# A change to a kernel

A Trainium2 kernel in raw Bass. Each change is traced through the code before it is run; then its result is given, and at the end why.

## The inputs

From the reference program:

~~~python
D_MODEL = 1024
BATCH = 1
SEQ = 512
DEPTH = 2
GRID_W = 64
Q_BLOCK = 128
HEAD_DIM = 64
EPS = 1e-6
A_HEADS = 8
A_KV_HEADS = 2
A_GROUP = A_HEADS // A_KV_HEADS
A_WIDTH = A_HEADS * HEAD_DIM
A_KV_WIDTH = A_KV_HEADS * HEAD_DIM
ROPE_THETA = 10000.0
B_WIDTH = D_MODEL // 2
B_GROUPS = 8
CONV_WIDTH = 31
EVEN_IN = A_WIDTH + 2 * A_KV_WIDTH + 2 * B_WIDTH
EVEN_MIX = A_WIDTH + B_WIDTH
C_HEADS = 8
C_HEAD_DIM = D_MODEL // (2 * C_HEADS)
C_WIDTH = 2 * C_HEADS * C_HEAD_DIM
ODD_IN = 3 * C_WIDTH
REL_BUCKETS = 32
REL_MAX_DIST = 128
MOE_GROUPS = 4
MOE_PER_GROUP = 8
MOE_EXPERTS = MOE_GROUPS * MOE_PER_GROUP
MOE_TOPK = 2
MOE_HIDDEN = 512
MOE_BLOCK = 128
N_EVEN = (DEPTH + 1) // 2
N_ODD = DEPTH // 2
kernel_name = 'hybrid_gqa_conformer_diffattn_hmoe_encoder'
_drawn_inputs = setup_inputs
def setup_inputs(seed: int = 0) -> dict:
    key = jax.random.key(seed)
    ks = jax.random.split(key, 32)
    f32 = jnp.float32
    def nrm(k, shape, scale):
        return jax.random.normal(k, shape, f32) * scale
    def gain(k, shape):
        return 1.0 + 0.02 * jax.random.normal(k, shape, f32)
    D = D_MODEL
    return {
        'x': jax.random.normal(ks[0], (BATCH, SEQ, D), f32),
        'norm_mix': gain(ks[1], (DEPTH, D)),
        'norm_ffn': gain(ks[2], (DEPTH, D)),
        'norm_final': gain(ks[3], (D,)),
        'ev_w_in': nrm(ks[4], (N_EVEN, D, EVEN_IN), D ** -0.5),
        'ev_q_norm': gain(ks[5], (N_EVEN, HEAD_DIM)),
        'ev_k_norm': gain(ks[6], (N_EVEN, HEAD_DIM)),
        'ev_conv_w': nrm(ks[7], (N_EVEN, CONV_WIDTH, B_WIDTH), CONV_WIDTH ** -0.5),
        'ev_conv_b': nrm(ks[8], (N_EVEN, B_WIDTH), 0.02),
        'ev_gn_g': gain(ks[9], (N_EVEN, B_WIDTH)),
        'ev_gn_b': nrm(ks[10], (N_EVEN, B_WIDTH), 0.02),
        'ev_w_out': nrm(ks[11], (N_EVEN, EVEN_MIX, D), EVEN_MIX ** -0.5),
        'od_w_in': nrm(ks[12], (N_ODD, D, ODD_IN), D ** -0.5),
        'od_lam_q1': nrm(ks[13], (N_ODD, C_HEAD_DIM), 0.1),
        'od_lam_k1': nrm(ks[14], (N_ODD, C_HEAD_DIM), 0.1),
        'od_lam_q2': nrm(ks[15], (N_ODD, C_HEAD_DIM), 0.1),
        'od_lam_k2': nrm(ks[16], (N_ODD, C_HEAD_DIM), 0.1),
        'od_subln': gain(ks[17], (N_ODD, 2 * C_HEAD_DIM)),
        'od_w_out': nrm(ks[18], (N_ODD, C_WIDTH, D), C_WIDTH ** -0.5),
        'rel_bias': nrm(ks[19], (REL_BUCKETS, C_HEADS), 0.5),
        'moe_w_group': nrm(ks[20], (DEPTH, D, MOE_GROUPS), D ** -0.5),
        'moe_b_group': nrm(ks[21], (DEPTH, MOE_GROUPS), 0.01),
        'moe_w_expert': nrm(ks[22], (DEPTH, D, MOE_EXPERTS), D ** -0.5),
        'moe_b_expert': nrm(ks[23], (DEPTH, MOE_EXPERTS), 0.01),
        'moe_w1': nrm(ks[24], (DEPTH, MOE_EXPERTS, D, MOE_HIDDEN), D ** -0.5),
        'moe_w3': nrm(ks[25], (DEPTH, MOE_EXPERTS, D, MOE_HIDDEN), D ** -0.5),
        'moe_w2': nrm(ks[26], (DEPTH, MOE_EXPERTS, MOE_HIDDEN, D), MOE_HIDDEN ** -0.5),
    }
def setup_inputs(seed=0):
    import zlib
    import numpy as np
    out = dict(_drawn_inputs(seed))
    spreads = {}
    factors = {'norm_final': 9.07,
     'ev_q_norm': 5.047,
     'ev_k_norm': 4.614,
     'moe_b_group': 15.189,
     'od_subln': 3.725,
     'moe_b_expert': 2.721}
    for name, (base, spread) in spreads.items():
        noise = np.random.default_rng([zlib.crc32(name.encode()), seed]).standard_normal(out[name].shape)
        drawn = base * np.exp(spread * noise) if base else spread * noise
        out[name] = __import__('jax').numpy.asarray(drawn.astype(out[name].dtype))
    for name, factor in factors.items():
        out[name] = (out[name] * factor).astype(out[name].dtype)
    return out
~~~

## The kernel

This version passes the check below. Parts that the changes do not touch are left out, as marked.

~~~python
import math
P = 128
T, D = 512, 1024
TT, KD = T // P, D // P
DEPTH = 2
HD = 64
A_HEADS, A_KV = 8, 2
A_HEADS_PER_KV = A_HEADS // A_KV
CONV_W = 31
C_HEADS = 8
NG, NPG, NE = 4, 8, 32
FH = 512
FK = FH // P
HH = FH // 2
SLOT = 64
NBLK = NE + 2 * T // SLOT
RING = 3
LAM_INIT = 0.8 - 0.6 * math.exp(-0.3 * 1)
NB_L0, NB_L1 = 6, 8
REL = 1024
RB_W = T + 3 * P
C_COLS = {}
# ... lines 23 to 28 left out
C_W = _at
P_COLS = {}
# ... lines 31 to 36 left out
P_W = _at
def build(nc, x, consts, params, bucket, norm_final, ev_w_in, ev_w_out, od_w_in, od_w_out, w1, w3, w2, out):
# ... lines 39 to 43 left out
    ALU, ACT, AX = mybir.AluOpType, mybir.ActivationFunctionType, mybir.AxisListType.X
    ctx = ExitStack()
    with ctx:
# ... lines 47 to 49 left out
            def __init__(self, at, size):
                self.at, self.end = at, at + size
            def take(self, name, shape, dt=F32):
                n = size_of[dt]
                for s in shape[1:]:
                    n *= s
                n = (n + 31) // 32 * 32
                t = nc.alloc_sbuf_tensor_at(name, shape, dt, offset=self.at)
                self.at += n
                assert self.at <= self.end, name
                return t
        KB = 1024
        ctx.enter_context(nc.sbuf_tensor("arena", [P, (nc.sbuf_usable_end - base) // 4 - 64], F32))
# ... lines 63 to 69 left out
        X = keep.take("X", [P, TT, D])
        CT = keep.take("CT", [P, C_W])
        PR = keep.take("PR", [P, P_W])
# ... lines 73 to 75 left out
        def cst(name):
            a, w = C_COLS[name]
            return CT[:, a:a + w]
        def par(name):
            a, w = P_COLS[name]
            return PR[:, a:a + w]
        rows = Region(rows_at, 16 * KB)
        HN = rows.take("HN", [P, TT, D])
        PT = Region(rows_at, 16 * KB).take("PT", [P, 2, TT, T])
# ... lines 85 to 98 left out
            W2.append(ring.take(f"w2_{s}", [P, FK, D]))
        hTf = Region(ring_at + 128 * KB, 16 * KB).take("hTf", [P, KD, T])
        YG = Region(ring_at + 96 * KB, 32 * KB).take("YG", [P, 2 * TT, D])
        gfin = Region(ring_at, 4 * KB).take("gfin", [P, D])
        m0 = Region(ring_at + 32 * KB, 112 * KB)
        hi0, lo0 = m0.take("hi0", [P, KD, T], F32R), m0.take("lo0", [P, KD, T], F32R)
        raw0 = m0.take("raw0", [P, 2, 4, 512])
        whi0, wlo0 = m0.take("whi0", [P, 4, 512], F32R), m0.take("wlo0", [P, 4, 512], F32R)
        zqk = m0.take("zqk", [P, TT, 640])
        v0 = m0.take("v0", [P, TT, P])
        sg0 = m0.take("sg0", [P, 4, T])
        hpad = m0.take("hpad", [P, 4, T + CONV_W - 1])
        kvT = sg0[:, 0:2, :]
        ctmp = Region(ring_at + 96 * KB, 8 * KB).take("ctmp", [P, 4, T])
        qT0 = m0.take("qT0", [P, 4, T])
        kz0 = m0.take("kz0", [P, A_KV, 2, T])
        m1 = Region(ring_at, 144 * KB)
        raw1 = m1.take("raw1", [P, 2, 4, 512])
        whi1, wlo1 = m1.take("whi1", [P, 4, 512], F32R), m1.take("wlo1", [P, 4, 512], F32R)
        hi1, lo1 = m1.take("hi1", [P, KD, T], F32R), m1.take("lo1", [P, KD, T], F32R)
        qT1 = m1.take("qT1", [P, 8, T])
        kT1 = m1.take("kT1", [P, 8, T])
        v1 = m1.take("v1", [P, TT, D])
        kz1 = m1.take("kz1", [P, 2, 2, T])
        Wb = m1.take("Wb", [P, 2, RB_W])
        Pm = m1.take("Pm", [P, 2, 2, T])
        osb = m1.take("osb", [P, 3, T])
        tl = Region(tail_at, tail_size)
        bkt = tl.take("bkt", [32, REL])
        line = tl.take("line", [8, REL])
        tl = Region(tail_at, tail_size)
# ... lines 130 to 135 left out
        slotsel = tl.take("slotsel", [P, 8, SLOT])
        blksel = tl.take("blksel", [P, 8, NBLK + 1])
        sm = Region(small_at, 8 * KB)
        mx = sm.take("mx", [P, 64])
# ... lines 140 to 158 left out
        OH = sm.take("OH", [P, TT, 2, NE])
# ... lines 160 to 166 left out
        sloti = keep2.take("sloti", [P, 8], U32)
        idxI = keep2.take("idxI", [SLOT, NBLK + 1], U32)
        icol = keep2.take("icol", [SLOT, 1], U32)
        icol2 = keep2.take("icol2", [P, 1])
# ... lines 171 to 175 left out
        B = [ctx.enter_context(nc.psum_tensor(f"bank{i}", [P, 512], F32)) for i in range(8)]
        hn_dram = [nc.dram_tensor(f"hn_dram{l}", (T, D), F32, kind="Internal").ap() for l in range(DEPTH)]
        y_dram = [nc.dram_tensor(f"y_dram{l}", (NBLK * SLOT, D), F32, kind="Internal").ap() for l in range(DEPTH)]
        skew_dram = nc.dram_tensor("skew_dram", (8, P, REL), F32, kind="Internal").ap()
        def sem(name):
            return ctx.enter_context(nc.semaphore(name))
# ... lines 182 to 184 left out
        s_sq, s_rstd, s_hn, s_htps, s_hi, s_lo = (sem(n) for n in ("s_sq", "s_rstd", "s_hn", "s_htps", "s_hi", "s_lo"))
# ... lines 186 to 188 left out
        s_gfree = [sem("s_gfree0"), sem("s_gfree1")]
        s_tab, s_tab2, s_zero0, s_conv, s_convd = sem("s_tab"), sem("s_tab2"), sem("s_zero0"), sem("s_conv"), sem("s_convd")
        s_kvT, s_kvtr = sem("s_kvT"), sem("s_kvtr")
        s_cprod, s_cadd, s_convp = sem("s_cprod"), sem("s_cadd"), sem("s_convp")
# ... lines 193 to 208 left out
        s_hfa, s_hfd = sem("s_hfa"), sem("s_hfd")
        s_oln, s_orms = sem("s_oln"), sem("s_orms")
        s_mix = [sem("s_mix0"), sem("s_mix1")]
        def sems2(name):
            return [sem(f"{name}_{l}") for l in range(DEPTH)]
        s_hnst, s_lgps, s_lgT, s_lgtr, s_rt, s_M, s_gexp, s_rank, s_cnt, s_nb, s_bst, s_sel, s_idx, s_tabs = (
            sem(n) for n in ("s_hnst", "s_lgps", "s_lgT", "s_lgtr", "s_rt", "s_M", "s_gexp", "s_rank", "s_cnt", "s_nb", "s_bst",
                             "s_sel", "s_idx", "s_tabs"))
        s_w13 = [[sem(f"s_w13_{l}_{s}") for s in range(RING)] for l in range(DEPTH)]
        s_w2 = [[sem(f"s_w2_{l}_{s}") for s in range(RING)] for l in range(DEPTH)]
        s_icol, s_xg, s_xtr, s_xT, s_g1, s_sg, s_h, s_htr, s_hT, s_g2, s_yev, s_yst = (
            sems2(n) for n in ("s_icol", "s_xg", "s_xtr", "s_xT", "s_g1", "s_sg", "s_h", "s_htr", "s_hT", "s_g2", "s_yev", "s_yst"))
        s_mv = sems2("s_mv")
        s_yg = [sem(f"s_yg_{j}") for j in range(2 * TT)]
        s_all = sem("s_all")
        s_mo = sems2("s_mo")
        s_out, s_cbf, s_y0 = sem("s_out"), sem("s_cbf"), sem("s_y0")
        ev_in, ev_out = ev_w_in[0], ev_w_out[0]
        od_in, od_out = od_w_in[0], od_w_out[0]
# ... lines 228 to 231 left out
        FEATURE_MAJOR = {1, 2, 3, 6, 7, 8, 9}
        def stage(G):
            return (raw0, whi0, wlo0) if G < NB_L0 else (raw1, whi1, wlo1)
        def load_group(sp, G):
            raw = stage(G)[0]
            w, col, width = groups[G]
            for half in range(2):
                c = 2 * G + half
                if c >= 2:
                    sp.wait_ge(s_ulo, 4 * (c - 1))
                sp.dma_start(raw[:, c % 2, :, 0:width],
                             w[half * 512:half * 512 + 512, col:col + width].rearrange("(k p) n -> p k n", p=P)
                             ).then_inc(s_raw[c % 2], 16)
        def split_hi(act, G, k):
            raw, whi, _ = stage(G)
            w = groups[G][2]
            u, c = 8 * G + k, 2 * G + k // 4
            act.wait_ge(s_raw[c % 2], 16 * (c // 2 + 1))
            if k >= 4:
                act.wait_ge(s_used, 7 * G + k - 3)
            elif G >= 1 and k < 3:
                act.wait_ge(s_used, 7 * (G - 1) + k + 5)
            elif G >= 1:
                act.wait_ge(s_gdone, 4 * G)
            act.activation(whi[:, u % 4, 0:w], raw[:, c % 2, k % 4, 0:w], ACT.Copy).then_inc(s_uhi, 1)
        def split_lo(dve, G, k):
            raw, whi, wlo = stage(G)
            w = groups[G][2]
            u, c = 8 * G + k, 2 * G + k // 4
            dve.wait_ge(s_uhi, u + 1)
            dve.tensor_tensor(wlo[:, u % 4, 0:w], raw[:, c % 2, k % 4, 0:w],
                              whi[:, u % 4, 0:w].bitcast(F32), ALU.subtract).then_inc(s_ulo, 1)
        def dense(pe, G, hi, lo, after=None, chunk=None):
# ... lines 265 to 290 left out
        def swapped_halves(ap):
            return ap.rearrange("p (h two s) -> p h two s", two=2, s=16)
        def bcast(ap, n):
            return ap.unsqueeze(2).broadcast_to([ap.shape[0], ap.shape[1], n])
        conv_w = par("convw").rearrange("p (c w) -> p c w", c=4)
        DVE_CHUNKS = 2
# ... lines 297 to 299 left out
        def load_bias(eng, h):
            src = bass.AP(skew_dram.tensor, h * P * REL + P - 1, [[REL - 1, P], [1, RB_W]])
            eng.dma_start(Wb[:, h % 2, :], src).then_inc(s_wb[h % 2], 16)
        @block.sync
        def _(sp):
# ... lines 305 to 309 left out
            sp.wait_ge(s_line, 2)
            sp.dma_start(skew_dram, line[:, :].unsqueeze(1).broadcast_to([8, P, REL])).then_inc(s_line_st, 16)
            load_group(sp, 1)
            def load_w13(l, s, e):
                src = slice(e, e + 1) if isinstance(e, int) else bass.ds(e, 1)
                for j, w in enumerate((w1, w3)):
                    sp.dma_start(W13[s][:, j, :, :], w[l, src].rearrange("e (k p) f -> p (e k) f", p=P)
                                 ).then_inc(s_w13[l][s], 16)
            def load_w2(l, s, e):
                src = slice(e, e + 1) if isinstance(e, int) else bass.ds(e, 1)
                sp.dma_start(W2[s][:, :, :], w2[l, src].rearrange("e (k p) d -> p (e k) d", p=P)
                             ).then_inc(s_w2[l][s], 16)
            for l in range(DEPTH):
# ... lines 323 to 327 left out
                else:
                    tot = sp.snap(sp.value_load(blkI[0:1, NE:NE + 1], min_val=NE, max_val=NBLK))
                    sp.wait_ge(s_g2[0], tot)
                    for G in range(NB_L0, NB_L0 + NB_L1 - 1):
                        load_group(sp, G)
                        if G == NB_L0 + 1:
                            sp.wait_ge(s_rstd, 3)
                            sp.wait_ge(s_line_st, 16)
                            for h in range(2):
                                load_bias(sp, h)
                    for h in range(2, C_HEADS):
                        sp.wait_ge(s_mx[1], 8 * (h - 1))
                        load_bias(sp, h)
                    load_group(sp, NB_L0 + NB_L1 - 1)
                sp.wait_ge(s_gdone, 4 * (NB_L0 if l == 0 else NB_L0 + NB_L1))
                if l == 1:
                    load_w13(1, 0, 0)
                load_w2(l, 0, 0)
                load_w13(l, 1, 1)
                sp.wait_ge(s_hnst, 16 * l + 16)
                load_w2(l, 1, 1)
                load_w13(l, 2, 2)
                sp.wait_ge(s_lgps, l + 1)
                sp.wait_ge(s_xg[l], 16)
                load_w2(l, 2, 2)
                sp.wait_ge(s_bst, 2 * l + 2)
                def refill(s, e):
                    done = sp.snap(sp.value_load(blkI[0:1, slice(e - 2, e - 1) if isinstance(e, int) else bass.ds(e - 2, 1)],
                                                 min_val=1, max_val=NBLK))
                    sp.wait_ge(s_g1[l], done * 2)
                    load_w13(l, s, e)
                    sp.wait_ge(s_g2[l], done)
                    load_w2(l, s, e)
                with sp.Fori(1, NE // RING) as i:
                    for s in range(RING):
                        refill(s, sp.snap(i * RING + s))
                for e in range(NE // RING * RING, NE):
                    refill(e % RING, e)
            tot = sp.snap(sp.value_load(blkI[0:1, NE:NE + 1], min_val=NE, max_val=NBLK))
            sp.wait_ge(s_g2[1], tot)
            sp.dma_start(gfin[:, :], norm_final.rearrange("(a d) -> a d", a=1).broadcast_to([P, D])).then_inc(s_gfin, 16)
            sp.wait_ge(s_out, 16 * TT)
        @block.tensor
        def _(pe):
# ... lines 372 to 378 left out
            def transposes(i, after=None):
                for k in range(KD):
                    for t in range(TT):
                        if k == 0:
                            pe.wait_ge(s_hn, TT * i + t + 1)
                        last = pe.transpose(B[k][:, t * P:t * P + P], HN[:, t, k * P:k * P + P], ident)
                    last.then_inc(s_htps, 1)
                    if after and k in after:
                        after[k]()
            def mixer0():
                transposes(0)
                pe.wait_ge(s_lo, KD)
                def kv_transposes():
                    for j in range(2):
                        pe.wait_ge(s_kvT, j + 1)
                        for t in range(TT):
                            last = pe.transpose(B[6 + j][:, t * P:t * P + P], kvT[:, j, t * P:t * P + P], ident)
                        last.then_inc(s_kvtr, 1)
# ... lines 397 to 406 left out
                N = A_HEADS * TT
                for n in range(N + 4):
                    if n < N:
                        h, qt = n // TT, n % TT
                        if n >= 2:
                            pe.wait_ge(s_exp[0], n - 1)
                        pe.matmul(B[n % 2][:, :], qT0[:, h // 2, qt * P:qt * P + P], kz0[:, h // A_HEADS_PER_KV, h % 2, :],
                                  start=True, stop=True).then_inc(s_s[0], 1)
                    m = n - 2
# ... lines 416 to 433 left out
                def group_mean(c):
                    if c < DVE_CHUNKS:
                        pe.wait_ge(s_convd, c + 1)
                    else:
                        pe.wait_ge(s_convp, c - DVE_CHUNKS + 1)
                    if c >= 1:
                        pe.wait_ge(s_gcen, c)
                    pe.matmul(B[6][:, :], cst("blk64"), sg0[:, c, :], start=True, stop=True).then_inc(s_gmean, 1)
                def group_variance(c):
                    pe.wait_ge(s_gsq, c + 1)
                    if c >= 1:
                        pe.wait_ge(s_grs, c)
                    pe.matmul(B[7][:, :], cst("blk64"), P0[:, c % 2, :], start=True, stop=True).then_inc(s_gvar, 1)
                    if c < 3:
                        group_mean(c + 1)
# ... lines 449 to 451 left out
            def mixer1():
# ... lines 453 to 458 left out
                def mean_squares(h):
                    pe.wait_ge(s_osq, h + 1)
                    if h >= 1:
                        pe.wait_ge(s_ors, h)
                    pe.matmul(B[7][:, :], cst("mean128"), osq[:, :], start=True, stop=True).then_inc(s_ms, 1)
                N = C_HEADS * TT
# ... lines 465 to 495 left out
            def router(l):
                w = par("wr").rearrange("p (l k n) -> p l k n", l=DEPTH, k=KD)
                def logits(k):
                    pe.wait_ge(s_hfa if k % 2 else s_hfd, KD // 2 * l + k // 2 + 1)
                    return pe.matmul(B[0][0:NG + NE, :], w[:, l, k, :], hTf[:, k, :], start=k == 0, stop=k == KD - 1)
                transposes(2 * l + 1, {k: (lambda k=k: logits(k - 2)) for k in range(2, KD)})
                logits(KD - 2)
                logits(KD - 1).then_inc(s_lgps, 1)
                pe.wait_ge(s_lgT, l + 1)
                for t in range(TT):
                    last = pe.transpose(B[1][:, t * 64:t * 64 + NG + NE], logT[:, t * P:t * P + P], ident[0:NG + NE, 0:NG + NE])
                last.then_inc(s_lgtr, 1)
                pe.wait_ge(s_M, l + 1)
                pe.wait_ge(s_cbf, 3)
                for t in range(TT):
                    for u in range(t + 1):
                        last = pe.matmul(B[2][:, t * NE:t * NE + NE], cbf[:, 0 if u == t else 1, :], Mb[:, u, :],
                                         start=u == 0, stop=u == t)
                last.then_inc(s_rank, 1)
                for t in range(TT):
                    last = pe.matmul(B[3][0:NE, 0:1], Mb[:, t, :], cbf[:, 1, 0:1], start=t == 0, stop=t == TT - 1)
                last.then_inc(s_cnt, 1)
                pe.wait_ge(s_nb, l + 1)
                pe.matmul(B[4][:, 0:NE + 1], nbb[:, :], cbf[0:NE, 2, 0:NE + 1], start=True, stop=True).then_inc(s_cnt, 1)
                pe.wait_ge(s_sel, l + 1)
                for j in range(8):
                    last = pe.matmul(B[5][0:SLOT, 0:NBLK + 1], slotsel[:, j, :], blksel[:, j, :], start=j == 0, stop=j == 7)
                last.then_inc(s_idx, 1)
            def experts(l):
                pe.wait_ge(s_tabs, l + 1)
                def row_transposes():
                    pe.transpose(B[0][:, 0:P], xg2[:, 0:P], ident)
                    for k in range(1, KD):
                        last = pe.transpose(B[0][:, k * SLOT:k * SLOT + SLOT], xg[:, k * P:k * P + P], ident[0:SLOT, 0:SLOT])
                    return last
                def hidden_transposes(c):
                    bank = B[(2, 5)[c]]
                    pe.transpose(bank[:, 0:P], hh2[:, 2 * c * P:2 * c * P + P], ident)
                    return pe.transpose(bank[:, SLOT:2 * SLOT], hh[:, (2 * c + 1) * P:(2 * c + 2) * P], ident[0:SLOT, 0:SLOT])
                def expert(e, s, use):
                    at = (lambda v: slice(v, v + 1)) if isinstance(e, int) else (lambda v: bass.ds(v, 1))
                    b0 = pe.snap(pe.value_load(blkI[0:1, at(e)], min_val=0, max_val=NBLK))
                    b1 = pe.snap(pe.value_load(blkI[0:1, at(e + 1)], min_val=1, max_val=NBLK))
                    with pe.Fori(b0, b1) as b:
                        pe.wait_ge(s_w13[l][s], 32 * use)
# ... lines 541 to 547 left out
                        for c in range(2):
                            pe.wait_ge(s_h[l], 2 * b + c + 1)
                            hidden_transposes(c).then_inc(s_htr[l], 1)
                            if c == 0:
                                pe.wait_ge(s_xg[l], 16 * b + 32)
                                row_transposes().then_inc(s_xtr[l], 1)
                                pe.wait_ge(s_w2[l][s], 16 * use)
# ... lines 555 to 560 left out
                        last.then_inc(s_g2[l], 1)
                pe.wait_ge(s_xg[l], 16)
                row_transposes().then_inc(s_xtr[l], 1)
                with pe.Fori(0, NE // RING) as i:
# ... lines 565 to 567 left out
                for e in range(NE // RING * RING, NE):
                    expert(e, e % RING, e // RING + 1)
            for l in range(DEPTH):
                (mixer0, mixer1)[l]()
                router(l)
                experts(l)
        @block.scalar
        def _(act):
# ... lines 576 to 581 left out
            def rms(i, ready):
                act.activation(tabw[:, 0:1], cst("eps6"), ACT.Ln)
                for t in range(TT):
                    act.wait_ge(*ready(t))
                    act.activation(HN[:, t, :], X[:, t, :], ACT.Square, accum_out=stats[:, t:t + 1]).then_inc(s_sq, 1)
                act.wait_ge(s_sq, (TT + 1) * i + TT)
                act.activation(stats[:, 4:8], stats[:, 0:4], ACT.Ln, scale=1.0 / D, bias=cst("eps6")).then_inc(s_sq, 1)
                act.wait_ge(s_sq, (TT + 1) * (i + 1))
                act.activation(stats[:, 8:12], stats[:, 4:8], ACT.Exp, scale=-0.5).then_inc(s_rstd, 1)
            def mixer_input(i, l, hi):
                for k in range(KD):
                    act.wait_ge(s_htps, KD * i + k + 1)
                    act.activation(hi[:, k, :], B[k][:, :], ACT.Copy, scale=par("nmix")[:, l * KD + k:l * KD + k + 1]
                                   ).then_inc(s_hi, 1)
            def splits(G, middle=None, second=None, ks=range(KD)):
                for k in ks:
                    split_hi(act, G, k)
                    if k == 1 and second:
                        second()
                    if k == 3 and middle:
                        middle()
            def evacuate(G, write):
                for a in range(4):
                    act.wait_ge(s_gdone, 4 * G + a + 1)
                    write(a, B[4 * (G % 2) + a]).then_inc(s_gfree[G % 2], 1)
            def mixer0():
# ... lines 608 to 611 left out
                def kv():
                    for a in range(2):
                        act.wait_ge(s_gdone, 4 + 2 * a + 2)
                        act.activation(kvT[:, a, :], B[4 + a][:, :], ACT.Copy).then_inc(s_kvT, 1)
                splits(2, kv)
                act.wait_ge(s_gfree[0], 4)
                act.wait_ge(s_gfree[1], 4)
                act.activation(ropetmp[:, :, :], zqk[:, :, :], ACT.Square).then_inc(s_zsq, 1)
                def head_rstd():
                    act.wait_ge(s_zss, 1)
                    act.activation(ssq[:, :], ssq[:, :], ACT.Ln, scale=1.0 / HD, bias=cst("eps6")).then_inc(s_zsq, 1)
                    act.wait_ge(s_zsq, 2)
                    act.activation(ssq[:, :], ssq[:, :], ACT.Exp, scale=-0.5).then_inc(s_zrs, 1)
                splits(3, lambda: evacuate(2, lambda a, b: act.activation(sg0[:, a, :], b[:, :], ACT.Sigmoid)), head_rstd)
                for j in range(4):
                    if j == 0:
                        act.wait_ge(s_y0, 32)
                    act.wait_ge(s_qktr, j + 1)
                    act.activation(qT0[:, j, :], B[j][:, :], ACT.Copy).then_inc(s_qk, 1)
                act.wait_ge(s_qktr, 5)
                act.wait_ge(s_gfree[1], 8)
                def product(i):
                    w, c = pool_taps[i]
                    if i >= 6:
                        act.wait_ge(s_cadd, i - 5)
                    if w == 0:
                        ins = act.activation(sg0[:, c, :], hpad[:, c, 0:T], ACT.Identity, scale=conv_w[:, c, 0:1], bias=par("convb")[:, c:c + 1])
                    else:
                        ins = act.activation(ctmp[:, i % 4, :], hpad[:, c, w:w + T], ACT.Copy, scale=conv_w[:, c, w:w + 1])
                    ins.then_inc(s_cprod, 1)
                N = A_HEADS * TT
                for n in range(N + 3):
# ... lines 644 to 682 left out
            def mixer1():
# ... lines 684 to 688 left out
                        def mid():
                            evacuate(6, lambda a, b: act.activation(qT1[:, a, :], b[:, :], ACT.Copy, scale=HD ** -0.5))
                    elif G == 9:
                        def mid():
                            evacuate(8, lambda a, b: act.activation(kT1[:, a, :], b[:, :], ACT.Copy))
                    elif G == 11:
                        def mid():
                            evacuate(10, lambda a, b: act.activation(v1[:, a, 0:512], b[:, :], ACT.Copy))
# ... lines 697 to 699 left out
                N = C_HEADS * TT
# ... lines 701 to 732 left out
                        act.activation(msum[:, h % 2, :], B[7][:, :], ACT.Copy).then_inc(s_ors, 1)
                        if h % 2:
                            act.wait_ge(s_ors, h + 1)
                            act.activation(msum[:, :, :], msum[:, :, :], ACT.Ln, bias=cst("eps5")).then_inc(s_oln, 1)
                            act.wait_ge(s_oln, h // 2 + 1)
                            act.activation(msum[:, :, :], msum[:, :, :], ACT.Exp, scale=-0.5).then_inc(s_orms, 1)
                    if n >= 16 and n % (2 * TT) == 0:
                        for h in range((n - 16) // TT, (n - 16) // TT + 2):
                            act.wait_ge(s_on, h + 1)
                            act.activation(hi1[:, h, :], osb[:, h % 3, :], ACT.Copy, scale=lamt[:, 7:8]).then_inc(s_cathi[1], 1)
                splits(12, ks=range(4, KD))
                splits(13)
            def router(l):
                i = 2 * l + 1
                rms(i, lambda t: (s_mix[l], t + 1 + TT))
                for k in range(1, KD, 2):
                    act.wait_ge(s_htps, KD * i + k + 1)
                    act.activation(hTf[:, k, :], B[k][:, :], ACT.Copy, scale=par("nffn")[:, l * KD + k:l * KD + k + 1]).then_inc(s_hfa, 1)
                act.wait_ge(s_lgps, l + 1)
                act.activation(logT[:, :], B[0][0:NG + NE, :], ACT.Copy).then_inc(s_lgT, 1)
                act.wait_ge(s_rt, 2 * l + 1)
                act.activation(r4[:, 8:12, :].rearrange("p a b -> p (a b)"), g8[:, :, 0:4], ACT.Exp).then_inc(s_gexp, 1)
                act.wait_ge(s_rt, 2 * l + 2)
                act.activation(r4[:, 5, :], r4[:, 4, :], ACT.Exp).then_inc(s_gexp, 1)
            def experts(l):
                act.wait_ge(s_bst, 2 * l + 2)
                tot = act.snap(act.value_load(blkI[0:1, NE:NE + 1], min_val=NE, max_val=NBLK))
                act.activation(r4[:, 11, :], r4[:, 4, :], ACT.Copy).then_inc(s_yev[l], 1)
                act.activation(r4[:, 10, :], r4[:, 4, :], ACT.Copy).then_inc(s_yst[l], 1)
                y = y_dram[l].rearrange("(b s) d -> b s d", s=SLOT)
                with act.Fori(0, tot) as b:
                    for c in range(2):
# ... lines 765 to 774 left out
                    for j in range(2):
                        act.dma_start(y[bass.ds(b, 1), :, j * 512:j * 512 + 512].rearrange("b s n -> (b s) n"),
                                      ysb[j * SLOT:j * SLOT + SLOT, :]).then_inc(s_yst[l], 16)
            for l in range(DEPTH):
                (mixer0, mixer1)[l]()
                router(l)
# ... lines 781 to 786 left out
        def _(dve):
# ... lines 788 to 800 left out
            def normalise(i):
                dve.wait_ge(s_rstd, i + 1)
                for t in range(TT):
                    dve.tensor_scalar(HN[:, t, :], X[:, t, :], stats[:, 8 + t:9 + t], None, ALU.mult).then_inc(s_hn, 1)
            def mixer_input(i, l, hi, lo):
                for k in range(KD):
                    dve.wait_ge(s_hi, KD * (i // 2) + k + 1)
                    dve.scalar_tensor_tensor(out=lo[:, k, :], in0=B[k][:, :], scalar=par("nmix")[:, l * KD + k:l * KD + k + 1],
                                             in1=hi[:, k, :].bitcast(F32), op0=ALU.mult, op1=ALU.subtract).then_inc(s_lo, 1)
            def splits(G, middle=None, then=None, ks=range(KD)):
                for k in ks:
                    split_lo(dve, G, k)
                    if k == 3 and middle:
                        middle()
                    if then and k in then:
                        then[k]()
            def evacuate(G, write, signal=True):
                for a in range(4):
                    dve.wait_ge(s_gdone, 4 * G + a + 1)
                    write(a, B[4 * (G % 2) + a]).then_inc(s_gfree[G % 2], 1)
            def add_residual(l, half):
                G = (4, 12)[l] + half
                def write(a, b):
                    return dve.tensor_tensor(X[:, a, half * 512:half * 512 + 512], b[:, :], X[:, a, half * 512:half * 512 + 512], ALU.add)
                for a in range(4):
                    dve.wait_ge(s_gdone, 4 * G + a + 1)
                    write(a, B[4 * (G % 2) + a]).then_inc(s_mix[l], 1)
            def mixer0():
# ... lines 829 to 854 left out
                def head_squares():
                    dve.wait_ge(s_zsq, 1)
                    dve.tensor_reduce(ssq[:, :], ropetmp[:, :, :].rearrange("p t (h d) -> p (t h) d", d=HD), AX, ALU.add).then_inc(s_zss, 1)
                def head_scale():
                    dve.wait_ge(s_zrs, 1)
                    z3 = zqk[:, :, :].rearrange("p t (h d) -> p (t h) d", d=HD)
                    dve.tensor_tensor(z3, z3, bcast(ssq[:, :], HD), ALU.mult).then_inc(s_zn, 1)
# ... lines 862 to 871 left out
                dve.wait_ge(s_gfree[0], 8)
                dve.wait_ge(s_zero0, 2)
                evacuate(3, lambda a, b: dve.tensor_tensor(hpad[:, a, 15:15 + T], b[:, :], sg0[:, a, :], ALU.mult))
                dve.wait_ge(s_qktr, 5)
                dve.wait_ge(s_zero0, 1)
                for kv_ in range(A_KV):
                    for o in range(2):
                        dve.tensor_copy(kz0[o * HD:o * HD + HD, kv_, o, :], B[4][kv_ * HD:kv_ * HD + HD, :]).then_inc(s_qk, 1)
                N = A_HEADS * TT
                def normalise_p(m):
                    dve.wait_ge(s_exp[0], m + 1)
                    dve.reciprocal(rsum[:, m:m + 1], ssum[:, m:m + 1]).then_inc(s_rs[0], 1)
                    dve.wait_ge(s_rs[0], m + 1)
                    dve.tensor_scalar(P0[:, m % 3, :], P0[:, m % 3, :], rsum[:, m:m + 1], None, ALU.mult).then_inc(s_pn[0], 1)
                def cat_lo(j):
                    dve.wait_ge(s_cathi[0], j + 1)
                    dve.tensor_tensor(lo0[:, j, :], B[4 + j % 2][:, :], hi0[:, j, :].bitcast(F32), ALU.subtract).then_inc(s_cat[0], 1)
# ... lines 889 to 915 left out
            def mixer1():
# ... lines 917 to 925 left out
                N = C_HEADS * TT
# ... lines 927 to 939 left out
                def head_norm(h):
                    dve.wait_ge(s_orms, h // 2 + 1)
                    dve.tensor_tensor(osb[:, h % 3, :], osb[:, h % 3, :], msum[:, h % 2, :], ALU.mult).then_inc(s_on, 1)
                def head_lo(h):
                    dve.wait_ge(s_cathi[1], h + 1)
                    dve.scalar_tensor_tensor(out=lo1[:, h, :], in0=osb[:, h % 3, :], scalar=lamt[:, 7:8], in1=hi1[:, h, :].bitcast(F32),
                                             op0=ALU.mult, op1=ALU.subtract).then_inc(s_cat[1], 1)
                def heads(n):
                    if n >= 15 and n % (2 * TT) == 7:
                        for h in range((n - 15) // TT, (n - 15) // TT + 2):
                            head_norm(h)
                    if n >= 17 and n % (2 * TT) == 1:
                        for h in range((n - 17) // TT, (n - 17) // TT + 2):
                            head_lo(h)
# ... lines 954 to 967 left out
                    if n >= 1:
                        difference(n - 1)
                    heads(n)
                difference(N - 1)
                for n in range(N, N + 10):
                    if n == N + 4:
                        splits(12, ks=range(4))
                    heads(n)
                splits(12, ks=range(4, KD))
                splits(13)
                add_residual(1, 0)
                add_residual(1, 1)
            def router(l):
                i = 2 * l + 1
                normalise(i)
                for k in range(0, KD, 2):
                    dve.wait_ge(s_htps, KD * i + k + 1)
                    dve.tensor_scalar(hTf[:, k, :], B[k][:, :], par("nffn")[:, l * KD + k:l * KD + k + 1], None, ALU.mult
                                      ).then_inc(s_hfd, 1)
                step = [0]
                s_v = s_mv[l]
                def count(ins):
                    step[0] += 1
                    ins.then_inc(s_v, 1)
                def link(ins):
                    step[0] += 1
                    ins.then_inc(s_v, 1)
                    dve.wait_ge(s_v, step[0])
                link(dve.memset(g8[:, :, :], -3.0e38))
                dve.wait_ge(s_lgtr, l + 1)
                lgp = B[1][:, 0:TT * 64].rearrange("p (t n) -> p t n", t=TT)[:, :, 0:NG + NE]
                br = par("br").rearrange("p (l n) -> p l n", l=DEPTH)[:, l, :].unsqueeze(1).broadcast_to([P, TT, NG + NE])
                link(dve.tensor_tensor(lg[:, :, :], lgp, br, ALU.add))
                link(dve.tensor_copy(g8[:, :, 0:NG], lg[:, :, 0:NG]))
# ... lines 1002 to 1006 left out
                link(dve.tensor_copy(gf, gi[:, :, 0]))
                dve.tensor_tensor(g8[:, :, 0:NG], lg[:, :, 0:NG], gm[:, :, 0:1].broadcast_to([P, TT, NG]), ALU.subtract
                                  ).then_inc(s_rt, 1)
                it = cst("iota")
                link(dve.tensor_tensor(ohg[:, :, :], it[:, 0:NG].unsqueeze(1).broadcast_to([P, TT, NG]), bcast(gf, NG), ALU.is_equal))
                for t in range(TT):
                    (link if t == TT - 1 else count)(dve.tensor_tensor(elw[:, t, :, :], lg[:, t, NG:NG + NE].rearrange("p (g e) -> p g e", g=NG),
# ... lines 1014 to 1024 left out
                for j in range(2):
                    (link if j else count)(dve.tensor_tensor(OH[:, :, j, :], it[:, 0:NE].unsqueeze(1).broadcast_to([P, TT, NE]),
                                           bcast(eid[:, :, j], NE), ALU.is_equal))
                dve.tensor_tensor(Mb[:, :, :], OH[:, :, 0, :], OH[:, :, 1, :], ALU.add).then_inc(s_M, 1)
# ... lines 1029 to 1042 left out
                link(dve.tensor_copy(nbk[:, 0:1], B[3][0:NE, 0:1]))
                link(dve.tensor_tensor(nbk[:, 1:8], nbk[:, 0:1].broadcast_to([NE, 7]), cst("thr")[0:NE, :], ALU.is_gt))
                link(dve.tensor_reduce(nbk[:, 8:9], nbk[:, 1:8], AX, ALU.add))
                link(dve.tensor_scalar(nbk[:, 9:10], nbk[:, 8:9], 1.0, None, ALU.add))
                dve.tensor_copy(nbb[:, :], nbk[:, 9:10].broadcast_to([NE, P])).then_inc(s_nb, 1)
                dve.wait_ge(s_cnt, 2 * l + 2)
                dve.tensor_copy(blkI[:, :], B[4][0:1, 0:NE + 1]).then_inc(s_bst, 1)
                dve.tensor_copy(blkf[:, :], B[4][:, 0:NE + 1]).then_inc(s_bst, 1)
                dve.wait_ge(s_bst, 2 * l + 2)
                link(dve.tensor_tensor(thrm[:, :, :], bcast(rk[:, 0, :], 7), cst("thr").unsqueeze(1).broadcast_to([P, 8, 7]), ALU.is_ge))
                link(dve.tensor_reduce(rk[:, 1, :], thrm[:, :, :], AX, ALU.add))
                bs = blkf[:, 0:NE].unsqueeze(1).broadcast_to([P, 8, NE])
                link(dve.tensor_tensor(pk[:, :, :, :].rearrange("p t j e -> p (t j) e"), OH[:, :, :, :].rearrange("p t j e -> p (t j) e"), bs, ALU.mult))
                link(dve.tensor_reduce(rk[:, 2, :], pk[:, :, :, :].rearrange("p t j e -> p (t j) e"), AX, ALU.add))
# ... lines 1057 to 1061 left out
                link(dve.tensor_copy(sloti[:, :], rk[:, 5, :]))
                dve.tensor_tensor(slotsel[:, :, :], it.unsqueeze(1).broadcast_to([P, 8, SLOT]), bcast(rk[:, 4, :], SLOT), ALU.is_equal)
                link(dve.tensor_tensor(blksel[:, :, :], it[:, 0:NBLK + 1].unsqueeze(1).broadcast_to([P, 8, NBLK + 1]), bcast(rk[:, 3, :], NBLK + 1), ALU.is_equal))
                for t in range(TT):
                    last = dve.tensor_scalar(blksel[:, 2 * t:2 * t + 2, :], blksel[:, 2 * t:2 * t + 2, :], cst("tok")[:, t:t + 1], None, ALU.mult)
# ... lines 1067 to 1069 left out
                dve.wait_ge(s_idx, l + 1)
                dve.tensor_copy(idxI[:, :], B[5][0:SLOT, 0:NBLK + 1]).then_inc(s_tabs, 1)
                dve.wait_ge(s_hnst, 16 * l + 16)
                link(dve.memset(xg2[SLOT:P, 0:P], 0.0))
# ... lines 1074 to 1076 left out
            def experts(l):
                tot = dve.snap(dve.value_load(blkI[0:1, NE:NE + 1], min_val=NE, max_val=NBLK))
                gain = bcast(par("nffn")[:, l * KD:l * KD + KD], SLOT)
                def rows():
                    dve.tensor_tensor(xT[:, :, :], B[0][:, :].rearrange("p (k s) -> p k s", k=KD), gain, ALU.mult).then_inc(s_xT[l], 1)
# ... lines 1082 to 1090 left out
            def combine(l):
                for t in range(TT):
                    for j in range(2):
                        dve.wait_ge(s_yg[2 * t + j], 16 * (l + 1))
                        if j:
                            dve.wait_ge(s_mo[l], 2 * t + 1)
                        dve.scalar_tensor_tensor(out=X[:, t, :], in0=YG[:, 2 * t + j, :], scalar=wgt[:, t, j:j + 1], in1=X[:, t, :],
                                                 op0=ALU.mult, op1=ALU.add).then_inc(s_mo[l], 1)
            for l in range(DEPTH):
                (mixer0, mixer1)[l]()
                router(l)
                experts(l)
                combine(l)
            normalise(4)
            dve.wait_ge(s_gfin, 16)
            for t in range(TT):
                dve.wait_ge(s_hn, 4 * TT + t + 1)
                dve.tensor_tensor(HN[:, t, :], HN[:, t, :], gfin[:, :], ALU.mult).then_inc(s_hn, 1)
        @block.gpsimd
        def _(pool):
            pool.memset(kz0[:, :, :, :], 0.0).then_inc(s_zero0, 1)
            pool.memset(hpad[:, :, :], 0.0).then_inc(s_zero0, 1)
            pool.memset(qT0[:, :, :], 0.0).then_inc(s_zero0, 1)
            pool.wait_ge(s_zero0, 3)
            for l in range(DEPTH):
                pool.dma_start(y_dram[l][NE * SLOT:NBLK * SLOT, :].rearrange("(a p) d -> p a d", p=P),
                               qT0[:, 0:2, :].rearrange("p a t -> p (a t)").unsqueeze(1).broadcast_to([P, (NBLK - NE) * SLOT // P, D])
                               ).then_inc(s_y0, 16)
            pool.wait_ge(s_const, 32)
            for j, g in enumerate(("qn", "kn")):
                pool.tensor_tensor(gc[:, j, :, :], cst("ropec").rearrange("p (t d) -> p t d", t=TT),
                                   par(g).unsqueeze(1).broadcast_to([P, TT, HD]), ALU.mult).then_inc(s_tab, 1)
                sv = cst("ropes").rearrange("p (t h two s) -> p t h two s", t=TT, two=2, s=16)
                ov = gs[:, j, :, :].rearrange("p t (h two s) -> p t h two s", two=2, s=16)
                gv = swapped_halves(par(g))
                for o in range(2):
                    pool.tensor_tensor(ov[:, :, :, o, :], sv[:, :, :, o, :], gv[:, :, 1 - o, :].unsqueeze(1).broadcast_to([P, TT, 2, 16]),
                                       ALU.mult).then_inc(s_tab2, 1)
            pool.wait_ge(s_zn, 1)
            pool.wait_ge(s_tab2, 4)
            for t in range(TT):
                for j, (a, n) in enumerate(((0, A_HEADS), (A_HEADS, A_KV))):
                    src = zqk[:, t, a * HD:(a + n) * HD].rearrange("p (h g two s) -> p h g two s", g=2, two=2, s=16)
                    dst = ropetmp[:, t, a * HD:(a + n) * HD].rearrange("p (h g two s) -> p h g two s", g=2, two=2, s=16)
                    tab = gs[:, j, t, :].rearrange("p (g two s) -> p g two s", two=2, s=16)
                    for o in range(2):
                        last = pool.tensor_tensor(dst[:, :, :, o, :], src[:, :, :, 1 - o, :],
                                                  tab[:, :, o, :].unsqueeze(1).broadcast_to([P, n, 2, 16]), ALU.mult)
            last.then_inc(s_r2, 1)
            for i, (w, c) in enumerate(pool_taps):
                n_first = 4 - DVE_CHUNKS
                if w == 0:
                    continue
                pool.wait_ge(s_cprod, i + 1)
                if w >= 2:
                    pool.wait_ge(s_cadd, i - 2 * n_first + 1)
                last = w == CONV_W - 1
                pool.tensor_tensor(sg0[:, c, :], sg0[:, c, :], ctmp[:, i % 4, :], ALU.add).then_inc(s_convp if last else s_cadd, 1)
            def experts(l):
                pool.wait_ge(s_hn, (2 * l + 2) * TT)
                pool.dma_start(hn_dram[l].rearrange("(t p) d -> p t d", p=P), HN[:, :, :]).then_inc(s_hnst, 16)
                pool.wait_ge(s_tabs, l + 1)
                tot = pool.snap(pool.value_load(blkI[0:1, NE:NE + 1], min_val=NE, max_val=NBLK))
                pool.wait_ge(s_hnst, 16 * l + 16)
                more = pool.snap(tot + 1)
                with pool.Fori(0, more) as b:
# ... lines 1157 to 1160 left out
                    pool.indirect_dma_start(out=xg2[0:SLOT, :], out_offset=None, in_=hn_dram[l],
                                            in_offset=bass.IndirectOffsetOnAxis(ap=icol[:, :], axis=0)).then_inc(s_xg[l], 16)
                pool.wait_ge(s_yst[l], 32 * tot + 1)
                pool.tensor_tensor(icol2[:, :], CT[:, 0:1], CT[:, 0:1], ALU.mult).then_inc(s_all, 1)
                pool.wait_ge(s_all, l + 1)
                pool.wait_ge(s_y0, 32)
                for j in range(2 * TT):
                    pool.indirect_dma_start(out=YG[:, j, :], out_offset=None, in_=y_dram[l],
                                            in_offset=bass.IndirectOffsetOnAxis(ap=sloti[:, j:j + 1], axis=0)).then_inc(s_yg[j], 16)
            experts(0)
# ... lines 1171 to 1181 left out
def shape_constants():
    import numpy as np
    c = np.zeros((P, C_W), np.float32)
    def put(name, value):
        a, w = C_COLS[name]
        c[:, a:a + w] = value
# ... lines 1188 to 1201 left out
    ang = np.concatenate([np.tile((tok // 64)[:, None] * inv, 2), np.tile((tok % 64)[:, None] * inv, 2)], axis=1)
    sign = np.tile(np.repeat([-1.0, 1.0], 16), 2)
# ... lines 1204 to 1212 left out
def pack_params(d):
    import numpy as np
    pr = np.zeros((P, P_W), np.float32)
    def put(name, value, rows=P):
        a, w = P_COLS[name]
        pr[:rows, a:a + w] = value
# ... lines 1219 to 1232 left out
def kernel(**inputs):
# ... lines 1234 to 1244 left out
    args = [nc.dram_tensor(n, a.shape, mybir.dt.from_np(a.dtype), kind="ExternalInput").ap() for n, a in arrays.items()]
    args.append(nc.dram_tensor("out_dram", (1, T, D), mybir.dt.float32, kind="ExternalOutput").ap())
# ... lines 1247 to 1250 left out
~~~

## The check

Each version is built for the chip and then run in the instruction-level simulator with its race detector on. The run must end, and the outputs must be finite and agree with the reference within bounds. A version can fail by a data race, a semaphore race, a deadlock, NaN or inf, wrong values, a read of memory that it has not written, or a refusal by the build. The simulator fills memory that was never written with NaN and refuses most reads of bytes that still belong to an earlier tile.

## Change 1, to the kernel above

~~~diff
--- before.py
+++ after.py
@@ -111,6 +111,7 @@
         kvT = sg0[:, 0:2, :]
         ctmp = Region(ring_at + 96 * KB, 8 * KB).take("ctmp", [P, 4, T])
         qT0 = m0.take("qT0", [P, 4, T])
+        zeros = m0.take("zeros", [P, T])
         kz0 = m0.take("kz0", [P, A_KV, 2, T])
         m1 = Region(ring_at, 144 * KB)
         raw1 = m1.take("raw1", [P, 2, 4, 512])
@@ -342,13 +343,15 @@
                 sp.wait_ge(s_gdone, 4 * (NB_L0 if l == 0 else NB_L0 + NB_L1))
                 if l == 1:
                     load_w13(1, 0, 0)
+                if l == 0:
+                    sp.wait_ge(s_y0, 32)
                 load_w2(l, 0, 0)
                 load_w13(l, 1, 1)
                 sp.wait_ge(s_hnst, 16 * l + 16)
                 load_w2(l, 1, 1)
+                sp.wait_ge(s_xg[l], 16)
                 load_w13(l, 2, 2)
                 sp.wait_ge(s_lgps, l + 1)
-                sp.wait_ge(s_xg[l], 16)
                 load_w2(l, 2, 2)
                 sp.wait_ge(s_bst, 2 * l + 2)
                 def refill(s, e):
@@ -624,8 +627,6 @@
                     act.activation(ssq[:, :], ssq[:, :], ACT.Exp, scale=-0.5).then_inc(s_zrs, 1)
                 splits(3, lambda: evacuate(2, lambda a, b: act.activation(sg0[:, a, :], b[:, :], ACT.Sigmoid)), head_rstd)
                 for j in range(4):
-                    if j == 0:
-                        act.wait_ge(s_y0, 32)
                     act.wait_ge(s_qktr, j + 1)
                     act.activation(qT0[:, j, :], B[j][:, :], ACT.Copy).then_inc(s_qk, 1)
                 act.wait_ge(s_qktr, 5)
@@ -745,6 +746,7 @@
             def router(l):
                 i = 2 * l + 1
                 rms(i, lambda t: (s_mix[l], t + 1 + TT))
+                act.wait_ge(s_y0, 32)
                 for k in range(1, KD, 2):
                     act.wait_ge(s_htps, KD * i + k + 1)
                     act.activation(hTf[:, k, :], B[k][:, :], ACT.Copy, scale=par("nffn")[:, l * KD + k:l * KD + k + 1]).then_inc(s_hfa, 1)
@@ -980,6 +982,7 @@
             def router(l):
                 i = 2 * l + 1
                 normalise(i)
+                dve.wait_ge(s_y0, 32)
                 for k in range(0, KD, 2):
                     dve.wait_ge(s_htps, KD * i + k + 1)
                     dve.tensor_scalar(hTf[:, k, :], B[k][:, :], par("nffn")[:, l * KD + k:l * KD + k + 1], None, ALU.mult
@@ -1110,12 +1113,7 @@
         def _(pool):
             pool.memset(kz0[:, :, :, :], 0.0).then_inc(s_zero0, 1)
             pool.memset(hpad[:, :, :], 0.0).then_inc(s_zero0, 1)
-            pool.memset(qT0[:, :, :], 0.0).then_inc(s_zero0, 1)
-            pool.wait_ge(s_zero0, 3)
-            for l in range(DEPTH):
-                pool.dma_start(y_dram[l][NE * SLOT:NBLK * SLOT, :].rearrange("(a p) d -> p a d", p=P),
-                               qT0[:, 0:2, :].rearrange("p a t -> p (a t)").unsqueeze(1).broadcast_to([P, (NBLK - NE) * SLOT // P, D])
-                               ).then_inc(s_y0, 16)
+            pool.memset(zeros[:, :], 0.0).then_inc(s_zero0, 1)
             pool.wait_ge(s_const, 32)
             for j, g in enumerate(("qn", "kn")):
                 pool.tensor_tensor(gc[:, j, :, :], cst("ropec").rearrange("p (t d) -> p t d", t=TT),
@@ -1137,6 +1135,10 @@
                         last = pool.tensor_tensor(dst[:, :, :, o, :], src[:, :, :, 1 - o, :],
                                                   tab[:, :, o, :].unsqueeze(1).broadcast_to([P, n, 2, 16]), ALU.mult)
             last.then_inc(s_r2, 1)
+            pool.wait_ge(s_zero0, 3)
+            for l in range(DEPTH):
+                pool.dma_start(y_dram[l][NE * SLOT:NBLK * SLOT, :].rearrange("(p a) (h n) -> p (a h) n", p=P, n=T),
+                               zeros[:, :].unsqueeze(1).broadcast_to([P, (NBLK - NE) * SLOT // P * D // T, T])).then_inc(s_y0, 16)
             for i, (w, c) in enumerate(pool_taps):
                 n_first = 4 - DVE_CHUNKS
                 if w == 0:
~~~

### Trace

Step 1. The diff, in order.
- `zeros = m0.take("zeros", [P, T])`: a new 2 KiB buffer between `qT0` and `kz0`, so `kz0` moves up 2 KiB.
- Sync: for `l == 0`, `sp.wait_ge(s_y0, 32)` before `load_w2(l, 0, 0)`; `sp.wait_ge(s_xg[l], 16)` moves from before `load_w2(l, 2, 2)` to before `load_w13(l, 2, 2)`.
- Scalar `mixer0`: the `s_y0` wait before the first `qT0` write goes.
- Scalar and vector `router`: `wait_ge(s_y0, 32)` before the `hTf` writes.
- Pool, first block: the memset of `qT0` becomes one of `zeros`; the `s_zero0` wait and both `y_dram` DMAs leave.
- Pool, after the rope products: the wait and DMAs return, with `zeros` as source and a different row mapping.

Step 2. Does m0 still fit in 112 KiB = 114688 bytes? `hi0`, `lo0` and `raw0` take 16384 each, 49152. `whi0` and `wlo0` add 16384: 65536. `zqk` is 4*640*4 = 10240: 75776. `v0` 2048: 77824. `sg0` 8192: 86016. `hpad` is 4*542*4 = 8672, already a multiple of 32: 94688. `qT0` 8192: 102880. `zeros` 2048: 104928. `kz0` 8192: 113120. The assertion `self.at <= self.end` holds with 1568 bytes left.

Step 3. Which hand-placed buffers meet the new bytes? m0 starts at `ring_at + 32 KB`. In bytes from `ring_at`, `zeros` is 135648 to 137696 and `kz0` is 137696 to 145888. `hTf` is 131072 to 147456, so it covers both. `YG` ends at 131072 and `ctmp` is 98304 to 106496; neither touches `zeros`. The W2 slots are partly left out; any ring slot may be assumed to cover `zeros`. The m1 buffers cover it too, but only in layer 1.

Step 4. Are the new DMA's two sides the same shape and legal? `NBLK` = 32 + 1024/64 = 48, so the destination has 16*64 = 1024 rows of 1024. With p = 128 and n = 512, a = 8 and h = 2. The a step is 1024 and the h step 512, so `(a h)` is one dimension of 16 at step 512. The source count is evaluated left to right: 16*64//128 = 8, times 1024 = 8192, //512 = 16. Both are [128, 16, 512]. Partition p covers rows 8p to 8p+7, so p = 0 takes 0 to 7, p = 64 takes 512 to 519 and p = 127 takes 1016 to 1023. Every element is named once. The source repeats through a zero step, which the Trainium skill's DMA page allows for a source and not for a destination. Dim 0 of the SBUF side is the partition dimension. No cast occurs, since both sides are F32.

Step 5. Are the zeros written before the DMA reads them? Pool issues memsets of `kz0`, `hpad` and `zeros`, each adding 1 to `s_zero0`; then `pool.wait_ge(s_zero0, 3)` stands before the DMA loop. Three is reachable only with all three complete. The vector waits of 2 (`hpad`) and 1 (`kz0`) keep their meanings, because the order of the increments is unchanged. Closed by that wait.

Step 6. Does `qT0` lose a needed initial value? For j = 0, 1, 2, 3 scalar writes `qT0[:, j, :]` from `B[j][:, :]`, 128 partitions by 512 columns, so every element is written. The score matmul reads `qT0[:, h // 2, ...]`, with h // 2 from 0 to 3. The exact wait between those writes and the matmul is left out, but the writes' `s_qk` increments are untouched. With no DMA reading `qT0` any more, and no memset writing it, dropping the `s_y0` wait leaves no write-after-read there.

Step 7. Did the dropped scalar wait carry some other order? It implied `s_zero0` at 3, hence zero borders in `hpad`, which scalar's `product` reads. Scalar still runs `act.wait_ge(s_gfree[1], 8)` first. Its second four increments come from the vector `evacuate(3, ...)`, preceded by `dve.wait_ge(s_zero0, 2)`. For `kz0`, the vector copies follow `dve.wait_ge(s_zero0, 1)`. Both orders survive.

Step 8. Can the DMA still be reading `zeros` when `hTf` lands on it? `zeros` occupies parts of `hTf` k = 2 (from 135168) and k = 3 (to 139264). Vector writes even k, scalar writes odd k, and each now has `wait_ge(s_y0, 32)` before its first write. Two DMAs add 16 each, so 32 is met only when both have fully landed; an intermediate mixture cannot satisfy it. In layer 1 the value stays 32 and the waits pass at once.

Step 9. Can ring loads overwrite `zeros` early? On sync, `sp.wait_ge(s_y0, 32)` precedes all of layer 0's W2 loads and its loads of slots 1 and 2. The earlier `load_w13(0, 0, 0)` is in left-out lines; it was already issued beside live m0 buffers, and `m0` starts 32 KiB in. Layer 1's m1 groups come after `sp.wait_ge(s_g2[0], tot)`, later in the same stream.

Step 10. Does shifted `kz0` meet an early writer? Its tail to 145888 lies in `hTf` k = 7, from 145408. Scalar writes that after `s_htps` for k = 7, whose transposes follow all the attention matmuls in tensor program order, and the Trainium skill says matmuls complete in that order. The W2 slot 2 load is behind `s_lgps`, later still.

Step 11. Can the added waits close a cycle? `s_y0` needs pool to pass `s_const`, `s_zn` and `s_tab2`. `s_zn` comes from vector `head_scale`, which depends on scalar's `s_zrs`; scalar posts it in `splits(3, ..., head_rstd)`, before the `qT0` loop. None of these waits on `s_y0`. The DMAs are issued before the convolution taps, so pool need not finish convolution first. Sync reaches its wait only after `s_gdone` 24.

Step 12. Can moving the `s_xg` wait block sync? The first gather raises `s_xg[l]` to 16 after `s_tabs` and `s_hnst`. Those come from the router and the pool's `HN` store, which use no expert weights. Tensor's first `row_transposes` also precedes any `s_w13` wait. Some waits in the gather loop are left out; the old code demanded the same 16 before `load_w2(l, 2, 2)`, with only slots 0, 1 and W13 slot 2 loaded. Expert 0 uses slot 0, already issued. `load_w2(l, 2, 2)` still follows both `s_xg` and `s_lgps`, so nothing is weakened.

Step 13. Is `y_dram` ordered against the later zero writes? Scalar's stores in `experts(l)` come after its router, so after `s_y0` 32; block 32, the first zeroed one, cannot be stored before its zeros. Pool's gathers keep `pool.wait_ge(s_y0, 32)`. Both layers' tensors are covered by the one count.

Step 14. Do the moved DMAs upset their pool neighbours? Before them are rope products reading `zqk` and `gs`; after them the taps touch `sg0` and `ctmp`. Neither overlaps `zeros`, and `s_r2` is posted before the new wait. The tables no longer sit behind the `s_zero0` wait, but they read `CT` and `PR`, guarded by `s_const` 32; placements of `gc` and `gs` are left out.

Step 15. Weighing: no fault was found. The riskiest new access is the DMA read of `zeros` under `hTf`, closed by the two `wait_ge(s_y0, 32)` lines in the routers and by the sync wait for the ring. Remaining doubt lies in left-out placements. The forecast is that the version passes.

Verdict before the run: it passes the check (chance of passing: 88 in 100).

### Result

The version passed the check.

## Why change 1 passed

A near version failed with a data race:

~~~text
RaceCondition: Single-core race (core 0)
WRITE(hTf_70) without proper synchronization with prior op READ(zeros_84) that updates s_y0 to 32, but this WRITE only waited on s_y0 >= 0. The prior op is SDMA packets on SWDGE queue 0 (qPoolDynamic) engines 0,1,2,3,4,5,6,7,8,9,10,11,12,13,14,15 (#1 on engine 0).
Prior Instruction I-7062 :  PL DMACopy out=[dt.float32@y_dram1_set+2097152:[[512, 2048], [1, 1], [1, 512]]] in=[dt.float32@zeros_84_set:[[512, 128], [0, 16], [1, 512]]] queue=qPoolDynamic mode=Copy oob_is_err=True cce_op=AluOpType.bypass single_packet=False ant_dge_precooked=False  update:S[s_y0]+=16
[cut]
~~~

From that version to this one:

~~~diff
--- before.py
+++ after.py
@@ -747,4 +747,5 @@
                 i = 2 * l + 1
                 rms(i, lambda t: (s_mix[l], t + 1 + TT))
+                act.wait_ge(s_y0, 32)
                 for k in range(1, KD, 2):
                     act.wait_ge(s_htps, KD * i + k + 1)
@@ -982,4 +983,5 @@
                 i = 2 * l + 1
                 normalise(i)
+                dve.wait_ge(s_y0, 32)
                 for k in range(0, KD, 2):
                     dve.wait_ge(s_htps, KD * i + k + 1)
~~~

The change reads the zero rows from `zeros` instead of `qT0`, and reads them later, after the rope products. By the printed sizes, `zeros` lies 135648 to 137696 bytes past `ring_at`. `hTf` starts at 131072 with 2048 bytes per k, so `zeros` overlaps k = 2 (vector) and k = 3 (scalar).

The weak place is the router's first rewriting of those bytes while the two DMAs may still read them. The added `act.wait_ge(s_y0, 32)` and `dve.wait_ge(s_y0, 32)` close it: each DMA adds 16, so 32 needs both complete. That rule comes from the Trainium skill's DMA page.

The near version lacks exactly these two lines. Its message names WRITE(hTf_70) against READ(zeros_84), an `s_y0` update to 32, and a write that waited only for 0. The prior instruction, I-7062, is the `y_dram1` copy, the second of the two. The excerpt does not show the writing engine; by the offsets both engines write overlapping bytes.

In the passing kernel before the change, the source was `qT0`, and the removed scalar wait stood before its first rewrite. The pass does not settle a chip run.

The trace in hindsight. The forecast was right, for the right reason. Step 8 decided it: it placed `zeros` under `hTf` k = 2 and k = 3 and closed both with the router waits; the near version's message confirms the clash of `hTf` with `zeros`, though it does not print the k. The pass settles the doubts, as far as the simulator checks, about ring placement (step 9), the gather loop (step 12) and the placements of `gc` and `gs` (step 14), which rested on left-out lines.

To carry over. When a DMA gets a new source buffer in hand-placed memory and is issued later, work out in bytes what later reuses that buffer, and check that every engine writing there is ordered after the full count of all the DMAs, by its own wait or through another engine that waited.
